# A change to a kernel

A Trainium2 kernel in raw Bass. Each change is traced through the code before it is run; then its result is given, and at the end why.

## The inputs

From the reference program:

~~~python
D_MODEL = 1024
BATCH = 1
SEQ = 512
DEPTH = 1
DEC_BATCH = 8
DEC_SEQ = 1
PAST_LEN = 4096
PAGE_SIZE = 128
D_MIX = D_MODEL
D_POOL = D_MIX // 4
D_CONV = D_MIX // 4
D_LRU = D_MIX // 2
D_IN = D_POOL + 2 * D_CONV + 2 * D_LRU
SPLITS = (D_POOL, D_POOL + D_CONV, D_POOL + 2 * D_CONV, D_POOL + 2 * D_CONV + D_LRU)
POOL_WINDOWS = (2, 4, 8, 16)
N_POOL_GROUPS = len(POOL_WINDOWS)
POOL_GROUP = D_POOL // N_POOL_GROUPS
POOL_BUF = max(POOL_WINDOWS) - 1
CONV_WIDTH = 31
CONV_BUF = CONV_WIDTH - 1
LRU_CONV_WIDTH = 4
LRU_BUF = LRU_CONV_WIDTH - 1
LRU_HEADS = 8
LRU_HEAD_DIM = D_LRU // LRU_HEADS
LRU_C = 8.0
N_EXPERTS = 32
TOP_K = 4
D_FF = D_MODEL
SWIGLU_ALPHA = 1.702
SWIGLU_LIMIT = 7.0
MOE_BLOCK = 128
RMS_EPS = 1e-6
LN_EPS = 1e-5
kernel_name = "hybrid_pool_conformer_rglru_moe_decoder_step"
~~~

The reference program's inputs, by name, type and shape:

~~~text
x_prompt: float32 [1, 512, 1024]
x_sample: float32 [8, 1, 1024]
state_pool: float32 [1, 8, 15, 256]
state_conv: float32 [1, 8, 30, 256]
state_lru_conv: float32 [1, 8, 3, 512]
state_lru_h: float32 [1, 8, 512]
c_prompt: float32 [1, 1024]
c_sample: float32 [8, 1024]
ada_w: float32 [1, 1024, 6144]
ada_b: float32 [1, 6144]
norm1_g: float32 [1, 1024]
w_in: float32 [1, 1024, 1792]
pool_w: float32 [1, 4, 64, 64]
pool_scale: float32 [1, 256]
conv_dw: float32 [1, 31, 256]
conv_b: float32 [1, 256]
conv_ln_g: float32 [1, 256]
conv_ln_b: float32 [1, 256]
lru_conv_w: float32 [1, 4, 512]
lru_conv_b: float32 [1, 512]
lru_wa: float32 [1, 8, 64, 64]
lru_ba: float32 [1, 512]
lru_wx: float32 [1, 8, 64, 64]
lru_bx: float32 [1, 512]
lru_lambda: float32 [1, 512]
w_out: float32 [1, 1024, 1024]
norm2_g: float32 [1, 1024]
router_w: float32 [1, 1024, 32]
router_b: float32 [1, 32]
moe_w_gate: float32 [1, 32, 1024, 1024]
moe_b_gate: float32 [1, 32, 1024]
moe_w_up: float32 [1, 32, 1024, 1024]
moe_b_up: float32 [1, 32, 1024]
moe_w_down: float32 [1, 32, 1024, 1024]
moe_b_down: float32 [1, 32, 1024]
final_g: float32 [1024]
~~~

## The kernel

This version passes the check below. Parts that the changes do not touch are left out, as marked.

~~~python
from contextlib import ExitStack
import concourse.bass as bass
from concourse import mybir
F32 = mybir.dt.float32
F32R = mybir.dt.float32r
I32 = mybir.dt.int32
U32 = mybir.dt.uint32
ALU = mybir.AluOpType
ACT = mybir.ActivationFunctionType
AX = mybir.AxisListType
P = 128
D = 1024
# ... lines 13 to 15 left out
TT = SEQ // P + 1
# ... lines 17 to 23 left out
K_PE = 3
# ... lines 25 to 51 left out
def plan_turns():
    made, turns = set(), [[] for _ in range(E + 1)]
    for s, r in enumerate(ORDER):
# ... lines 55 to 62 left out
    return [[(n,) + t for n, (c, t) in enumerate(flat) if c == s - 1] for s in range(E + 1)], [t for _, t in flat]
# ... lines 64 to 77 left out
def trunk_program(nc, x_prompt, x_sample, state_pool, state_conv, state_lru_conv, state_lru_h, c_prompt, c_sample,
# ... lines 79 to 162 left out
    (x2e, g2b, fgb, bdn, g2s, WT, diag), T0 = place(
        6 * CH * 4, ("x2e", [P, TT, D], F32), ("g2b", [P, D], F32), ("fgb", [P, D], F32), ("bdn", [E, D], F32),
        ("g2s", [NB, D], F32), ("WT", [E, TT, P], F32), ("diag", [P, TT, K_PE, P], F32))
# ... lines 166 to 169 left out
    TAIL = (TT - 1,) + tuple(range(TT - 1))
# ... lines 171 to 177 left out
    with ctx:
        psum = ctx.enter_context(nc.psum_tensor("psum", [P, 8, 512], F32))
# ... lines 180 to 222 left out
        y_a, cur_done, cur_set, units_done = sem("y_a"), sem("cur_done"), sem("cur_set"), sem("units_done")
# ... lines 224 to 228 left out
        sde_done, diag_done, rows_summed = sem("sde_done"), sem("diag_done"), sem("rows_summed")
# ... lines 230 to 294 left out
        def _(sp):
# ... lines 296 to 315 left out
            for i, w in enumerate(WIN_ORDER):
# ... lines 317 to 402 left out
            for i, t in enumerate(TAIL):
# ... lines 404 to 406 left out
            for i, t in enumerate(TAIL):
# ... lines 408 to 413 left out
        def _(g):
            n_chain = [0]
            def link(ins):
                n_chain[0] += 1
                ins.then_inc(pool_chain, 1)
                g.wait_ge(pool_chain, n_chain[0])
# ... lines 420 to 502 left out
            def scatter(s):
                unit = unit_of(ORDER[s])
                for b, w in enumerate(BLOCKS[WIDTH[s]]):
# ... lines 506 to 544 left out
        def _(act):
            ac = nc.scalar
            n_chain = [0]
            def link(ins):
                n_chain[0] += 1
                ins.then_inc(act_chain, 1)
                act.wait_ge(act_chain, n_chain[0])
# ... lines 552 to 718 left out
            ada_rows(7)
            hi(C_WOUT + 3)
            act.wait_ge(tail_ps, 1)
            act.wait_ge(o_split, 4)
            act.wait_ge(oT_done, 4)
            ac.activation(tail[0:23, 0:256], bk[0][0:23, 0:256], ACT.Copy)
            ac.activation(tail[0:38, 256:512], bk[0][0:38, 256:512], ACT.Copy)
            ac.activation(tail[0:11, 512:1024], bk[1][0:11, :], ACT.Copy)
            ac.activation(tail[0:9, 1024:1536], bk[2][0:9, :], ACT.Copy).then_inc(tail_read, 1)
            act.wait_ge(tail_read, 1)
            for dst, src in ((pool_p[0, 0], tail[0:15, 0:256]), (pool_s[0, :, PB - 1, :], tail[15:23, 0:256]),
                             (conv_p[0, 0], tail[0:30, 256:512]), (conv_s[0, :, CB - 1, :], tail[30:38, 256:512]),
                             (lruc_p[0, 0], tail[0:3, 512:1024]), (lruc_s[0, :, LB - 1, :], tail[3:11, 512:1024]),
                             (lruh_p[0], tail[0:1, 1024:1536]), (lruh_s[0], tail[1:9, 1024:1536])):
                act.dma_start(dst, src).then_inc(tail_out, 16)
            def sq2(t, n):
                r = ROWS[t]
                act.wait_ge(x2_done, 2 * t + n + 1)
                link(ac.activation(bk[1][0:r, :], x2[0:r, t, 512 * n:512 * n + 512], ACT.Square,
                                   accum_out=cols[0:r, SSQ2 + 2 * t + n:SSQ2 + 2 * t + n + 1]))
            for t in range(TT):
                r = ROWS[t]
                sq2(t, 0)
                sq2(t, 1)
                c2 = SSQ2 + 2 * t
                link(ac.activation(cols[0:r, c2:c2 + 1], cols[0:r, c2:c2 + 1], ACT.Identity,
                                   bias=cols[0:r, c2 + 1:c2 + 2]))
                ac.activation(cols[0:r, SD2 + t:SD2 + t + 1], cols[0:r, c2:c2 + 1], ACT.Sqrt, scale=1.0 / D,
                              bias=cols[0:r, EPS:EPS + 1]).then_inc(sd2_done, 1)
                act.wait_ge(h2_ready, t + 1)
                act.dma_start(h2_d[t * P:t * P + r, :], h2f[0:r, t % 2, :]).then_inc(h2_spill[t % 2], 16)
                act.wait_ge(h2T_ps, t + 1)
                if t:
                    act.wait_ge(logit_ps, t)
                ac.activation(h2T[:, :, 0:r], psum[:, 2:4, :].rearrange("p a (k r) -> p (a k) r", k=4)[:, :, 0:r],
                              ACT.Copy).then_inc(h2T_done, 1)
            act.wait_ge(exp_in, 1)
            ac.activation(wts[:, :, :], wts[:, :, :], ACT.Exp).then_inc(exp_done, 1)
            act.wait_ge(tail_out, 128)
            def gated(end, banks):
                act.wait_ge(m_used, end)
                for b, bank in enumerate(banks):
                    ac.activation(glu[:, b, 0:bank.shape[1]], bank, ACT.Gelu_apprx_sigmoid).then_inc(glu_done, 1)
            def x_low(x, rows, count):
                act.wait_ge(xt_ps, count)
                ac.activation(x[:, 0:4, 0:rows], bk[6].rearrange("p (k n) -> p k n", k=4)[:, :, 0:rows], ACT.Copy)\
                    .then_inc(xg_a, 1)
            def y_rows(s):
                act.wait_ge(m_used, down_end(s + 1))
                for b, w in enumerate(BLOCKS[WIDTH[s]]):
                    n = blocks_before(s) + b
                    if n >= Y_BUFS:
                        act.wait_ge(y_out[n % Y_BUFS], 16 * (n // Y_BUFS))
                    ac.activation(yst(n % Y_BUFS)[:, 0:8 * w], down_bank(s, b), ACT.Copy).then_inc(y_a, 1)
            def a_turned(blocks, before, q=None):
                for b, w in enumerate(blocks):
                    act.wait_ge(at_ps, before + b + 1 if q is None else q * 2 + (before + b + 1))
                    ac.activation(aT[:, b, 0:w // 16, :].rearrange("p a b -> p (a b)"), bk[T_BANKS[b]][:, 0:8 * w], ACT.Copy)\
                        .then_inc(aT_a, 1)
            act.wait_ge(tables_done, 1)
            x_low(xb, GATHERS[0][1], 1)
            for s in range(E):
                gated(gate_end(s), [bank_of(G_BANKS, s, b) for b in range(len(BLOCKS[WIDTH[s]]))])
                for n, _, rows, x in TURNS[s + 1]:
                    x_low(xt[x], rows, n + 1)
                if s:
                    y_rows(s - 1)
                a_turned(BLOCKS[WIDTH[s]], blocks_before(s))
            act.wait_ge(WT_ps, 1)
            ac.activation(WT[:, 0:4, :].rearrange("p a b -> p (a b)"), bk[0][0:E, :], ACT.Copy)
            ac.activation(WT[:, 4, :], bk[1][0:E, 0:P], ACT.Copy).then_inc(WT_done, 1)
            act.wait_ge(m_used, 12 * E)
            last = ALL_BLOCKS - 1
            act.wait_ge(y_out[last % Y_BUFS], 16 * (last // Y_BUFS))
            ac.activation(yst(last % Y_BUFS), down_bank(E - 1, 0), ACT.Copy).then_inc(y_a, 1)
            def extra(q):
                x_low(xa, P, q + (ALL_TURNS + 1))
                gated(q * 12 + (12 * E + 4), (bk[4], bk[5]))
                a_turned((64, 64), ALL_BLOCKS, q)
                act.wait_ge(m_used, q * 12 + (12 * E + 12))
# ... lines 799 to 810 stand in the diff
                link(ac.activation(sq_e[0:r, :], acc[0:r, i % 2, :], ACT.Square,
                                   accum_out=cols[0:r, SSQ + i:SSQ + i + 1]))
                ac.activation(cols[0:r, RSTD + i:RSTD + i + 1], cols[0:r, SSQ + i:SSQ + i + 1], ACT.Sqrt,
                              scale=1.0 / D, bias=cols[0:r, EPS:EPS + 1]).then_inc(sde_done, 1)
            act.wait_ge(tail_out, 128)
        @block.vector
        def _(dve):
            v = nc.vector
            n_chain = [0]
            def mark(ins):
                n_chain[0] += 1
                ins.then_inc(dve_chain, 1)
                return n_chain[0]
            def link(ins):
                dve.wait_ge(dve_chain, mark(ins))
            def lo(c):
                dve.wait_ge(hi_done, split_no(c) + 1)
                v.tensor_tensor(w_lo[:, SLOT[c], :], raw[:, SLOT[c], :], hi_slot(c).bitcast(F32),
                                ALU.subtract).then_inc(lo_done, 1)
            def constants():
                u, w1, w2, w3 = (cols[:, SP8 + 4 * i:SP8 + 4 * i + 4] for i in (1, 2, 3, 0))
                link(v.tensor_scalar(w1, u, 2.0, None, ALU.add))
                link(v.reciprocal(w1, w1))
                link(v.tensor_tensor(u, u, w1, ALU.mult))
                link(v.tensor_tensor(w1, u, u, ALU.mult))
                link(v.tensor_scalar(w2, w1, 1.0 / 13, 1.0 / 11, ALU.mult, ALU.add))
                for kk in (9, 7, 5, 3, 1):
                    link(v.tensor_tensor(w2, w2, w1, ALU.mult))
                    link(v.tensor_scalar(w2, w2, 1.0 / kk, None, ALU.add))
                link(v.tensor_tensor(u, u, w2, ALU.mult))
                link(v.tensor_scalar(w2, prmT[:, 77:78 + 24:8], -1.0, 0.0, ALU.mult, ALU.max))
                link(v.scalar_tensor_tensor(w3, u, 2.0, w2, ALU.mult, ALU.add))
                link(v.tensor_scalar(sp_m4, w3, -4.0, None, ALU.mult))
                link(v.tensor_scalar(sp_2, w3, 2.0, None, ALU.mult))
                link(v.tensor_scalar(half_ba, prmT[:, 75:76 + 24:8], 0.5, None, ALU.mult))
                v.tensor_scalar(half_bx, prmT[:, 76:77 + 24:8], 0.5, None, ALU.mult).then_inc(lru_cols, 1)
                for m in range(2):
                    link(v.tensor_scalar(rc16[:, m, :], iota1[:, 0:16], cols[:, WCOL + 2 + m:WCOL + 3 + m], None, ALU.min))
                    link(v.reciprocal(rc16[:, m, :], rc16[:, m, :]))
            dve.wait_ge(silu_done, 1)
            v.tensor_tensor(c_all[:, :], c_all[:, :], modA[0:NC, 0:D], ALU.mult).then_inc(cT_ps, 1)
            dve.wait_ge(cT_ps, 2)
            src = bk[4][:, 0:KC * NC].rearrange("p (k c) -> p k c", k=KC)
            v.tensor_copy(cT[:, :, :], src).then_inc(cT_done, 1)
            dve.wait_ge(ss1_done, 1)
            link(v.reciprocal(cols[:, RSTD:RSTD + TT], cols[:, RSTD:RSTD + TT]))
            for t in range(TT):
                r = ROWS[t]
                v.tensor_scalar(x1[0:r, t, :], x1[0:r, t, :], cols[0:r, RSTD + t:RSTD + t + 1], None, ALU.mult)\
                    .then_inc(xn_done, 1)
            dve.wait_ge(prm_done, 1)
            constants()
            dve.wait_ge(modT_ps, 1)
            link(v.tensor_copy(mT[:, :, :], bk[2][:, 0:16 * NC].rearrange("p (a c) -> p a c", a=16)))
            link(v.tensor_scalar(mT[:, 8:16, :], mT[:, 8:16, :], 1.0, None, ALU.add))
            v.tensor_tensor(mT[:, 8:16, :], mT[:, 8:16, :], prmT[:, N1G:N1G + 8].unsqueeze(2).to_broadcast([P, 8, NC]),
                            ALU.mult).then_inc(modT_done, 1)
            dve.wait_ge(modT_done, 1)
            dve.wait_ge(xs_ps, 1)
            link(v.tensor_tensor(hs[:, :, :], bk[5][:, 0:KC * NB].rearrange("p (k b) -> p k b", k=KC),
                                 mT[:, 8:16, 0:NB], ALU.mult))
            link(v.tensor_tensor(hs[:, :, :], hs[:, :, :], mT[:, 0:8, 0:NB], ALU.add))
            link(v.tensor_copy(hT_hi[:, :, SEQ:TOK], hs[:, :, :]))
            link(v.tensor_tensor(hT_lo[:, :, SEQ:TOK], hs[:, :, :], hT_hi[:, :, SEQ:TOK].bitcast(F32), ALU.subtract))
            for k in range(KC):
                dve.wait_ge(h1_act, k + 1)
                link(v.tensor_copy(hT_hi[:, k, 0:SEQ], hf[:, k % 2, 0:SEQ]))
                v.tensor_tensor(hT_lo[:, k, 0:SEQ], hf[:, k % 2, 0:SEQ], hT_hi[:, k, 0:SEQ].bitcast(F32),
                                ALU.subtract).then_inc(hT_done, 1)
            lo(C_WIN)
            dve.wait_ge(hT_done, KC)
            v.tensor_tensor(wdiag[:, :, :, :, :].rearrange("p m g j c -> p (m g j) c"),
                            bk[6][:, 128:192].unsqueeze(2).to_broadcast([P, 64, 32]),
                            id4[:, :].unsqueeze(1).to_broadcast([P, 64, 32]), ALU.mult).then_inc(wdiag_done, 1)
            for i in range(1, 4):
                lo(C_WIN + i)
            def short_conv(m):
                dve.wait_ge(z_ev, (5, 6, 11, 12)[m])
                o = W[:, m % 2, :]
                S = sT_lru[:, m, :].rearrange("p (b r) -> p b r", b=NB)
# ... lines 891 to 1017 left out
            split_conv()
            after_root(2)
            lru_out(2)
            scale_rows(4)
            after_root(3)
            lru_out(3)
            scale_rows(5)
            split_pool()
            for i in range(WOUT):
                lo(C_WOUT + i)
            dve.wait_ge(x2_loaded, 32)
            dve.wait_ge(bc_loaded, 16 * BC_LOADS)
            for t in range(TT):
                r = ROWS[t]
                A2, sh2, g1 = (A2b, sh2b, g1b) if t < TT - 1 else (A2s, sh2s, g1s)
                hf2 = h2f[0:r, t % 2, :]
                if t >= 2:
                    dve.wait_ge(h2T_ps, t - 1)
                    dve.wait_ge(h2_spill[t % 2], 16 * (t // 2))
                wo_wait(dve, t)
                if t == TT - 1:
                    dve.wait_ge(rs_loaded, 80)
                for n in range(2):
                    q = slice(512 * n, 512 * n + 512)
                    if t < TT - 1:
                        link(v.tensor_tensor(hf2[:, q], bk[WO_BANK[t % 2] + n][0:r, :], g1[0:r, q], ALU.mult))
                    else:
                        for j in (2 * n, 2 * n + 1):
                            q4 = slice(256 * j, 256 * j + 256)
                            link(v.tensor_tensor(hf2[:, q4], bk[WO_BANK[0]][32 * j:32 * j + NB, 0:256], g1[0:r, q4],
                                                 ALU.mult))
                    v.tensor_tensor(x2[0:r, t, q], x2[0:r, t, q], hf2[:, q], ALU.add).then_inc(x2_done, 1)
                dve.wait_ge(x2_done, 2 * t + 2)
                sd = cols[0:r, SD2 + t:SD2 + t + 1]
                dve.wait_ge(sd2_done, t + 1)
                link(v.reciprocal(sd, sd))
                link(v.scalar_tensor_tensor(hf2, x2[0:r, t, :], sd, A2[0:r, :], ALU.mult, ALU.mult))
                v.tensor_tensor(hf2, hf2, sh2[0:r, :], ALU.add).then_inc(h2_ready, 1)
                if t == 1:
                    dve.wait_ge(bias_loaded, 128)
                    link(v.tensor_scalar(bias_raw[:, 1, :], bias_raw[:, 1, :], 1.0, None, ALU.add))
                    link(v.tensor_copy(btab[:, :, :], bias_raw[:, :, :]))
                    for q in (slice(E, 2 * E), slice(3 * E, 4 * E)):
                        link(v.tensor_tensor(btab[q, :, :], bias_raw[q, :, :], btab[q, :, :].bitcast(F32), ALU.subtract))
            dve.wait_ge(h2_ready, TT)
            link(v.memset(logit[:, :, :], 0.0))
            dve.wait_ge(logit_ps, TT)
            for t in range(TT):
                r = ROWS[t]
                link(v.tensor_tensor(logit[0:r, t, :], bk[0][0:r, E * t:E * t + E], rbb[0:r, :], ALU.add))
            for t in range(TT):
                link(v.max(v8[:, t, :], logit[:, t, :]))
                link(v.max_index(i8[:, t, :], v8[:, t, :], logit[:, t, :]))
            link(v.tensor_tensor(wts[:, :, :], v8[:, :, 0:K], v8[:, :, 0:1].to_broadcast([P, TT, K]), ALU.subtract))
            v.tensor_copy(i8f[:, :, :], i8[:, :, :]).then_inc(exp_in, 1)
            dve.wait_ge(exp_in, 1)
            link(v.tensor_tensor(hot[:, :, :, :], iota0[:, 0:E].unsqueeze(1).unsqueeze(1).to_broadcast([P, TT, K, E]),
                                 i8f[:, :, 0:K].unsqueeze(3).to_broadcast([P, TT, K, E]), ALU.is_equal))
            link(v.tensor_reduce(mask[:, :, :], hot[:, :, :, :].rearrange("p t j e -> p t e j"), AX.X, ALU.add))
            v.tensor_scalar(mask[:, TT - 1, :], mask[:, TT - 1, :], tri[:, NB:NB + 1], None, ALU.mult)\
                .then_inc(pp_done, 1)
            cnt, xe, base_, lowa, higha, cap, tmp, over_ = (smallE[:, i, :] for i in range(8))
            dve.wait_ge(pp_done, 2)
            link(v.tensor_copy(cnt, bk[5][:, TT * E:TT * E + E]))
            link(v.scalar_tensor_tensor(kcol[:, :], bk[5][0:E, 256:257], 32.0, kcol0[:, :], ALU.mult, ALU.add))
            link(v.scalar_tensor_tensor(krow[:, :], cnt[0:E, :], 32.0, krow0[:, :], ALU.mult, ALU.add))
            v.tensor_scalar(over[:, :], krow[:, :], kcol[:, 0:1], None, ALU.is_lt).then_inc(keys_done, 1)
            link(v.tensor_scalar(under[:, :], krow[:, :], kcol[:, 0:1], None, ALU.is_gt))
            link(v.tensor_reduce(rankc[:, :], under[:, :], AX.X, ALU.add))
            v.tensor_scalar(onehot[:, :], iota0[0:E, 0:E], rankc[:, 0:1], None, ALU.is_equal).then_inc(keys_done, 1)
            link(v.scalar_tensor_tensor(pp[:, :, :], bk[5][:, 0:TT * E].rearrange("p (t e) -> p t e", t=TT), 1.0,
                                        mask[:, :, :], ALU.add, ALU.mult))
            dve.wait_ge(ranks_ps, 1)
            rank = bk[4][:, 0:E]
            link(v.tensor_scalar(tmp, rank, -12.0, 0.0, ALU.add, ALU.min))
            link(v.scalar_tensor_tensor(lowa, rank, 16.0, tmp, ALU.add, ALU.add))
            for r in (4.0, 3.0):
                link(v.tensor_scalar(tmp, rank, r, -2.0, ALU.is_lt, ALU.mult))
                link(v.tensor_tensor(lowa, lowa, tmp, ALU.add))
            link(v.tensor_scalar(lowa, lowa, 64.0, None, ALU.mult))
# ... lines 1098 to 1104 stand in the diff
                link(v.scalar_tensor_tensor(xe, over_, float(P * b), xe, ALU.is_gt, ALU.add))
            link(v.tensor_tensor_scan(base_, ones[:, 0:E], xe, 0.0, ALU.mult, ALU.add))
            link(v.tensor_copy(task_i[:, N_AT:N_AT + 1], base_[0:1, E - 1:E]))
            bx = lambda x: x.unsqueeze(1).to_broadcast([P, XTRA, E])
            iq = iota1[:, 0:XTRA].unsqueeze(2).to_broadcast([P, XTRA, E])
            link(v.tensor_tensor(xsel2[:, :, :], bx(base_), iq, ALU.is_ge))
            link(v.tensor_tensor(base_, base_, xe, ALU.subtract))
            link(v.tensor_scalar(higha, base_, float(P), float(MAIN * P), ALU.mult, ALU.add))
            link(v.tensor_tensor(higha, higha, lowa, ALU.subtract))
            link(v.tensor_tensor(higha, higha, cap, ALU.subtract))
            bc = lambda x: x.unsqueeze(1).to_broadcast([P, TT, E])
            link(v.tensor_tensor(rowm[:, :, :], pp[:, :, :], bc(cap), ALU.is_gt))
            link(v.tensor_tensor(rowm[:, :, :], rowm[:, :, :], bc(higha), ALU.mult))
            link(v.tensor_tensor(rowm[:, :, :], rowm[:, :, :], bc(lowa), ALU.add))
            link(v.scalar_tensor_tensor(rowm[:, :, :], pp[:, :, :], -1.0, rowm[:, :, :], ALU.add, ALU.add))
            link(v.tensor_tensor(hotr[:, :, :, :], hot[:, :, :, :],
                                 rowm[:, :, :].unsqueeze(2).to_broadcast([P, TT, K, E]), ALU.mult))
            link(v.tensor_reduce(choice[:, :, :], hotr[:, :, :, :], AX.X, ALU.add))
            link(v.tensor_copy(rows_i[:, :, :], choice[:, :, :]))
            link(v.tensor_scalar(task_n[:, :, :], rows_i[:, :, :], 7, None, ALU.arith_shift_right))
            link(v.tensor_copy(task_f[:, :, :], task_n[:, :, :]))
            link(v.scalar_tensor_tensor(slot1[:, :, :], task_f[:, :, :], float(-P), choice[:, :, :], ALU.mult, ALU.add))
            link(v.tensor_scalar(slot1[:, :, :], slot1[:, :, :], 1.0, None, ALU.add))
            flat = lambda x: x[:, :, :].rearrange("p t j -> p (t j)").unsqueeze(2)
            link(v.tensor_tensor(slot_hot[:, :, :], iota1[:, :].unsqueeze(1).to_broadcast([P, TT * K, P]),
                                 flat(slot1).to_broadcast([P, TT * K, P]), ALU.is_equal))
            link(v.tensor_tensor(task_hot[:, :, :], iota0[:, :].unsqueeze(1).to_broadcast([P, TT * K, COLS]),
                                 flat(task_f).to_broadcast([P, TT * K, COLS]), ALU.is_equal))
            v.tensor_tensor(task_hot[:, :, :], task_hot[:, :, :],
                            flat(tokv).to_broadcast([P, TT * K, COLS]), ALU.mult).then_inc(slots_done, 1)
            link(v.tensor_tensor(xsel[:, :, :], bx(base_), iq, ALU.is_lt))
            link(v.tensor_tensor(xsel[:, :, :], xsel[:, :, :], xsel2[:, :, :], ALU.mult))
            link(v.tensor_tensor(xsel[:, :, :], xsel[:, :, :], bx(iota0[:, 0:E]), ALU.mult))
            link(v.tensor_reduce(etab[:, E:E + XTRA], xsel[:, :, :], AX.X, ALU.add))
            dve.wait_ge(ids_ps, 1)
            link(v.tensor_copy(etab[:, 0:E], bk[6][:, 0:E]))
            link(v.tensor_copy(task_i[:, 0:E + XTRA], etab[0:1, :]))
            dve.wait_ge(exp_done, 1)
            total = choice[:, :, 0:1]
            link(v.tensor_reduce(total.rearrange("p t a -> p (t a)"), wts[:, :, :], AX.X, ALU.add))
            link(v.reciprocal(total, total))
            link(v.tensor_tensor(wts[:, :, :], wts[:, :, :], total.to_broadcast([P, TT, K]), ALU.mult))
            for t in range(TT):
                w4 = tmpE4[:, :, :]
                link(v.tensor_tensor(w4, hot[:, t, :, :], wts[:, t, :].unsqueeze(2).to_broadcast([P, K, E]), ALU.mult))
                link(v.tensor_reduce(wfull[:, t, :], w4.rearrange("p j e -> p e j"), AX.X, ALU.add))
            dve.wait_ge(idx_ps, 1)
            found = bk[3][:, 0:COLS]
            link(v.tensor_scalar(idx_f[:, :], found, 0.0, 16384.0, ALU.is_equal, ALU.mult))
            link(v.scalar_tensor_tensor(idx_f[:, :], found, -1.0, idx_f[:, :], ALU.add, ALU.add))
            link(v.tensor_copy(sidx[:, :], idx_f[:, :]))
            dve.wait_ge(x2_spill, 16 * TT)
            dve.wait_ge(h2_spill[0], 48)
            dve.wait_ge(h2_spill[1], 32)
            v.tensor_scalar(gidx[:, :], sidx[:, :], 2, None, ALU.arith_shift_right).then_inc(tables_done, 1)
            dve.wait_ge(tables_done, 1)
            for h in range(2):
                for a in range(2):
                    link(v.tensor_scalar(sunit[64 * h:64 * h + 64, :, a], idx_f[64 * a:64 * a + 64, :], 2.0, float(h),
                                         ALU.mult, ALU.add))
            for a in range(2):
                for q in range(4):
                    link(v.tensor_scalar(qunit[32 * q:32 * q + 32, :, a], idx_f[64 * a:64 * a + 32, 0:15], 4.0, float(q),
                                         ALU.mult, ALU.add))
            v.sem_inc(units_done, 1)
            def bias_rows(col):
                v.tensor_tensor(sel[:, :], pmod[:, :], col.to_broadcast([P, P]), ALU.is_equal).then_inc(sel_done, 1)
            def clipped(end, banks):
                dve.wait_ge(m_used, end)
                for b, bank in enumerate(banks):
                    v.tensor_scalar(act_t[:, b, 0:bank.shape[1]], bank, 8.0, -6.0, ALU.min, ALU.max).then_inc(u_done, 1)
            def activate(blocks, before, q=None):
                for b, w in enumerate(blocks):
                    dve.wait_ge(u_done, before + b + 1 if q is None else q * 2 + (before + b + 1))
                    dve.wait_ge(glu_done, before + b + 1 if q is None else q * 2 + (before + b + 1))
                    v.scalar_tensor_tensor(act_t[:, b, 0:8 * w], glu[:, b, 0:8 * w], GLU_MAX, act_t[:, b, 0:8 * w],
                                           ALU.min, ALU.mult).then_inc(act_done, 1)
            def x_high(x, rows, count):
                dve.wait_ge(xt_ps, count)
                v.tensor_copy(x[:, 4:KC, 0:rows], bk[7].rearrange("p (k n) -> p k n", k=4)[:, :, 0:rows]).then_inc(xg_d, 1)
# ... lines 1185 to 1202 left out
            def combine(i, t):
# ... lines 1204 to 1210 left out
                link(v.scalar_tensor_tensor(two(A), two(yrow[i][0:r, K_PE, :]), wts[0:r, t, K_PE:K_PE + 1],
                                            psum[0:r, b:b + 2, :], ALU.mult, ALU.add))
                for j in range(K_PE + 1, K):
# ... lines 1214 to 1223 left out
            for i, t in enumerate(TAIL):
                combine(i, t)
                if i:
                    finish(i - 1, TAIL[i - 1])
            finish(TT - 1, TAIL[TT - 1])
        @block.tensor
        def _(pe):
# ... lines 1231 to 1525 left out
            def down(outs, widths, slot0, full):
                for j in range(4):
                    slot = (slot0 + j) % NBUF
                    pe.wait_ge(m_full[slot], full(j))
                    for size in (64, 32)[::(1, -1)[j % 2]]:
                        for kk in range(2):
                            k = 2 * j + kk
                            for b, (out, w) in enumerate(zip(outs, widths)):
                                n = w // 16
                                if w == size:
                                    last = products(out, w, aT[:, b, k % n, w * (k // n):w * (k // n) + w],
                                                    buf(slot)[:, D * kk:D * kk + D], k == 0, k == KC - 1)
                    last.then_inc(m_used, 1)
            def turn_act(widths):
                for b, w in enumerate(widths):
                    for j in range(w // 16):
                        last = turn(bk[T_BANKS[b]][:, P * j:P * j + P], act_t[:, b, 256 * (j // 2) + j % 2:256 * (j // 2) + 256:2], P)
                    last.then_inc(at_ps, 1)
            def parts_of(s):
                w, at_ = WIDTH[s], 64 * (unit_of(ORDER[s]) % 2)
                if w == 2:
                    return [(xa, at_)]
                return [(xb, 0), (xb, 64), (xc, 0)][:len(BLOCKS[w])]
            def full_at(c0):
                return lambda j: 16 * ((c0 + j) // NBUF + 1)
            turn_rows(0, GATHERS[0][1], 16, None, None)
            for s in range(E):
                c0, widths, before = first_chunk(s), BLOCKS[WIDTH[s]], blocks_before(s)
                pe.wait_ge(sel_done, s + 1)
                pe.wait_ge(xg_a, turns_before(s))
                pe.wait_ge(xg_d, turns_before(s))
                if s >= 3:
                    pe.wait_ge(y_a, blocks_before(s - 2))
                project(0, [bank_of(G_BANKS, s, b) for b in range(len(widths))], widths, parts_of(s), c0, full_at(c0))
                if s >= 2:
                    pe.wait_ge(y_a, blocks_before(s - 1))
                if s:
                    pe.wait_ge(aT_a, before)
                project(1, [bank_of(U_BANKS, s, b) for b in range(len(widths))], widths, parts_of(s), c0 + 4, full_at(c0 + 4))
                for n, _, rows, _ in TURNS[s + 1]:
                    turn_rows(n % 2, rows, 16 * (n // 2 + 1), before if before else None, n)
                if s:
                    pe.wait_ge(glu_done, before + len(widths))
                    down([down_bank(s - 1, b) for b in range(len(BLOCKS[WIDTH[s - 1]]))], BLOCKS[WIDTH[s - 1]],
                         c0 + 8, full_at(c0 + 8))
                pe.wait_ge(act_done, before + len(widths))
                pe.wait_ge(xg_a, turns_before(s + 1))
                pe.wait_ge(xg_d, turns_before(s + 1))
                turn_act(widths)
            for t in range(TT):
                out = bk[0][0:E, t * P:t * P + P] if t < 4 else bk[1][0:E, 0:P]
                last = turn(out, wfull[:, t, :], P)
            last.then_inc(WT_ps, 1)
            pe.wait_ge(y_a, ALL_BLOCKS - 1)
            pe.wait_ge(aT_a, ALL_BLOCKS)
            c0 = first_chunk(E)
            down([down_bank(E - 1, 0)], (64,), c0, full_at(c0))
            def extra(q):
                def full(c):
                    def count(j):
                        slot = (12 + c + j) % NBUF
                        return q * 16 + 16 * (-(-(12 * E - slot) // NBUF) + 1)
                    return count
                pe.wait_ge(y_a, q * 2 + ALL_BLOCKS)
                turn_rows(0, P, q * 16 + 16 * (len(range(0, ALL_TURNS, 2)) + 1), q * 2 + ALL_BLOCKS, q + ALL_TURNS)
                pe.wait_ge(xg_a, q + (ALL_TURNS + 1))
                pe.wait_ge(xg_d, q + (ALL_TURNS + 1))
                pe.wait_ge(sel_done, q + (E + 1))
                both = [(xa, 0), (xa, 64)]
                project(0, (bk[4], bk[5]), (64, 64), both, 12, full(0))
                project(1, (bk[0], bk[1]), (64, 64), both, 16, full(4))
                pe.wait_ge(act_done, q * 2 + (ALL_BLOCKS + 2))
                turn_act((64, 64))
                pe.wait_ge(aT_a, q * 2 + (ALL_BLOCKS + 2))
                down((bk[2], bk[3]), (64, 64), 20, full(8))
            pe.wait_ge(WT_done, 1)
            extras(pe, extra)
            def tail_out_banks(i):
                return [bk[2 * (i % 4) + n][0:ROWS[TAIL[i]], :] for n in range(2)]
            def bias_sums(i):
                t = TAIL[i]
                for n in range(2):
# ... lines 1608 to 1613 stand in the diff
            for i, t in enumerate(TAIL):
                r = ROWS[t]
                if i == 4:
                    pe.wait_ge(acc_done, 1)
                    bias_sums(i)
                pe.wait_ge(fetched[i], 16)
                for n in range(2):
                    for j in range(K_PE):
                        last = mm(tail_out_banks(i)[n], diag[0:r, i, j, 0:r], yrow[i][0:r, j, 512 * n:512 * n + 512],
                                  start=False, stop=(j == K_PE - 1))
                last.then_inc(yb_ps, 1)
_INS = ["x_prompt", "x_sample", "state_pool", "state_conv", "state_lru_conv", "state_lru_h", "c_prompt", "c_sample",
        "ada_w", "ada_b", "norm1_g", "w_in", "pool_w", "pool_scale", "conv_dw", "conv_b", "conv_ln_g", "conv_ln_b",
        "lru_conv_w", "lru_conv_b", "lru_wa", "lru_ba", "lru_wx", "lru_bx", "lru_lambda", "w_out", "norm2_g",
        "router_w", "router_b", "moe_w_gate", "moe_b_gate", "moe_w_up", "moe_b_up", "moe_w_down", "moe_b_down",
        "final_g"]
_OUTS = [(1, SEQ, D), (NB, 1, D), (1, 1, PB, D_POOL), (1, 1, CB, D_CONV), (1, 1, LB, D_LRU), (1, 1, D_LRU),
         (1, NB, PB, D_POOL), (1, NB, CB, D_CONV), (1, NB, LB, D_LRU), (1, NB, D_LRU)]
def kernel(**inputs):
    import numpy as np
    import concourse.bacc as bacc
    from concourse.bass_utils import run_bass_kernel_spmd
    nc = bacc.Bacc("TRN2", target_bir_lowering=False, num_devices=1)
    arrays, args = {}, []
    for name in _INS:
        a = np.ascontiguousarray(inputs[name])
        arrays[f"in_{name}"] = a
        args.append(nc.dram_tensor(f"in_{name}", a.shape, F32, kind="ExternalInput").ap())
    for i, shape in enumerate(_OUTS):
        args.append(nc.dram_tensor(f"out_{i}", shape, F32, kind="ExternalOutput").ap())
    trunk_program(nc, *args)
    r = run_bass_kernel_spmd(nc, [arrays], core_ids=[0])
    return tuple(r.results[0][f"out_{i}"] for i in range(len(_OUTS)))
~~~

## The check

Each version is built for the chip and then run in the instruction-level simulator with its race detector on. The run must end, and the outputs must be finite and agree with the reference within bounds. A version can fail by a data race, a semaphore race, a deadlock, NaN or inf, wrong values, a read of memory that it has not written, or a refusal by the build. The simulator fills memory that was never written with NaN and refuses most reads of bytes that still belong to an earlier tile.

## Change 1, to the kernel above

~~~diff
--- before.py
+++ after.py
@@ -799,12 +799,15 @@
                 for b in range(2):
                     act.wait_ge(y_out[X_BUFS[b]], q * 16 + 16 * y_uses(X_BUFS[b]))
                     ac.activation(yst(X_BUFS[b]), bk[2 + b], ACT.Copy).then_inc(y_a, 1)
-            for i, t in enumerate(TAIL):
+            def diagonals(i, t):
                 r = ROWS[t]
                 for j in range(K_PE):
                     ac.activation(diag[0:r, i, j, 0:r], ident[0:r, 0:r], ACT.Copy, scale=wts[0:r, t, j:j + 1])\
                         .then_inc(diag_done, 1)
+            for i in range(TT - 1):
+                diagonals(i, TAIL[i])
             extras(act, extra)
+            diagonals(TT - 1, TAIL[TT - 1])
             for i, t in enumerate(TAIL):
                 r = ROWS[t]
                 act.wait_ge(acc_done, i + 1)
@@ -1098,7 +1101,7 @@
             link(v.tensor_scalar(cap, rank, 2.0, 2.0, ALU.is_ge, ALU.mult))
             for r in (4.0, 8.0, 12.0):
                 link(v.scalar_tensor_tensor(cap, rank, r, cap, ALU.is_lt, ALU.add))
-            link(v.tensor_scalar(cap, cap, 32.0, None, ALU.mult))
+            link(v.tensor_scalar(cap, cap, 32.0, -20.0, ALU.mult, ALU.add))
             link(v.tensor_tensor(over_, cnt, cap, ALU.subtract))
             link(v.tensor_scalar(xe, over_, 0.0, None, ALU.is_gt))
             for b in range(1, 4):
@@ -1608,6 +1611,7 @@
                     mm(tail_out_banks(i)[n], WT[:, t, 0:ROWS[t]], bdn[:, 512 * n:512 * n + 512], start=True, stop=False)
             pe.wait_ge(e_loaded, 16 * (TT + 4))
             pe.wait_ge(y_a, ALL_BLOCKS)
+            pe.wait_ge(diag_done, K_PE * (TT - 1) + 1)
             for i in range(4):
                 bias_sums(i)
             pe.wait_ge(diag_done, K_PE * TT)
~~~

### Trace

1. The hunks, in order.
- Hunk 1 (ScalarE): the `diag` loop becomes `diagonals(i, t)`. Tiles i = 0 to TT-2 stay before `extras(act, extra)` and tile TT-1 moves after it. It touches `diag[:, i]`, `ident`, `wts` and `diag_done`.
- Hunk 2 (VectorE): `cap` becomes `cap*32 - 20`. It feeds `over_`, `xe`, `base_`, `higha`, `rowm` and `task_i[N_AT]`.
- Hunk 3 (TensorE): `pe.wait_ge(diag_done, K_PE * (TT - 1) + 1)` is added before `bias_sums`, which write banks 0 to 7.

2. Numbers. TT = 512/128 + 1 = 5, K_PE = 3, TAIL = (4, 0, 1, 2, 3). `diag_done` reaches 12 before `extras` (i = 0..3, t = 4, 0, 1, 2). It reaches 13, 14 and 15 after `extras` (i = 4, t = 3). The total is 15, which matches `K_PE * TT`. The new wait is 3*4 + 1 = 13, the first increment after the extras.

3. Hunk 2 values, before the -20.
- Ranks 0 and 1: (0+1+1+1)*32 = 96.
- Ranks 2 and 3: (2+3)*32 = 160.
- Ranks 4 to 7: 128. Ranks 8 to 11: 96. Ranks 12 to 31: 64.
- The sum is 192 + 320 + 512 + 384 + 1280 = 2688.

The new caps are 76, 140, 108, 76 and 44, with sum 2688 - 640 = 2048. The tokens number 512 + 8 = 520, with 4 choices each, so 2080 rows. Since 2080 > 2048, some expert overflows for any input, `xe` is nonzero, and at least one `extra(q)` runs. The extra path is certain after this change.

4. Do the smaller caps keep the row map sound? For `pp <= cap` the row is `pp - 1 + lowa`, a shorter part of the same main region. For `pp > cap`, `higha` is `base_*P + MAIN*P - lowa - cap`, so the row is `base_*128 + MAIN*128 + (pp - cap - 1)`. The same `cap` enters `over_`, `is_gt` and `higha`, so overflow rows start at the expert's first extra task. Unfilled slots get 16383 from `is_equal` 0 times 16384 minus 1, as for any short expert. `xe` counts at most 4 tasks, or 512 rows, and the overflow is at most 520 - 44 = 476. XTRA and `extras` are left out, so the table bound cannot be checked. The two-op `tensor_scalar` form already appears with immediates on SBUF, and the instruction stays inside `link`.

5. Can the moved diagonals deadlock? ScalarE's `extra(q)` waits on `xt_ps`, `m_used`, `at_ps` and `y_out`. TensorE produces the first three inside `extras(pe, extra)`, which comes before the new wait. `diagonals(4, 3)` has no wait. The `acc_done` wait comes after it on ScalarE, so 13 and 15 are reached without `yb_ps`. There is no cycle.

6. Reads and writes of the moved block. `wts` is normalised on VectorE before `tables_done`, and ScalarE passed `act.wait_ge(tables_done, 1)` long before. `diag[:, 4]` is a separate region from i = 0..3. Its reader, the `mm` at i = 4, stays behind `pe.wait_ge(diag_done, K_PE * TT)`.

7. Which hazard does the extra path open? With N extras, the last `down((bk[2], bk[3]), ...)` fills banks 2 and 3, and ScalarE reads them in `ac.activation(yst(X_BUFS[b]), bk[2 + b], ACT.Copy)`. `bias_sums(1)` writes `bk[2]` and `bk[3]` with `start=True`. `pe.wait_ge(y_a, ALL_BLOCKS)` covers only the main blocks, so it leaves this open.

8. Does 13 close it? Increment 13 is attached to an activation issued after both copies on ScalarE. The Trainium skill, page "PSUM — Partial Sum Buffer", states that the ScalarE queue is strict FIFO and that an increment attached to an engine instruction fires at its completion. The thirteenth increment therefore follows the copies of banks 2 and 3. A wait of 12 would have been met before the extras. All increments come from one engine in order, so 13 has one meaning.

9. Remaining banks in the last extra.
- Banks 4 and 5 (ScalarE `gated`) and banks 0 and 1 (VectorE `clipped`) are read before `act_done`, which TensorE awaits at `q * 2 + (ALL_BLOCKS + 2)`.
- Banks 6 and 7 are covered by the `xg_a` and `xg_d` waits.
- `T_BANKS` reads are covered by `aT_a`.
- Between extras, `pe.wait_ge(y_a, q * 2 + ALL_BLOCKS)` protects banks 2 and 3.

The extra code on the Sync and GpSimd queues, and part of VectorE's, is left out.

10. Weighing. Hunk 2 forces extras, and hunks 1 and 3 order the one exposed bank reuse. The riskiest access is `bias_sums(1)` writing banks 2 and 3 after the last extra's copies. It is closed by the wait on `diag_done` at 13. The residual risk is a race in unprinted extra-path code or an overrun of XTRA, and neither shows in the printed lines. The forecast is a pass.

Verdict before the run: it passes the check (chance of passing: 66 in 100).

### Result

The version passed the check.

## Why change 1 passed

A near version failed with a data race:

~~~text
PsumBankConflict: PSUM bank conflict (core 0): Activation READ(psum) and the earlier PE WRITE(psum) both use PSUM bank 2, partitions 0-31, and nothing orders them: the earlier instruction is PE instruction #7019 and engine Activation is only synchronized with PE instructions through #7016.
Prior Instruction I-10637 :  PE Matmult out=[dt.float32@psum_set+1024:[[4096, 128], [1, 512]]] in=[dt.float32@bdn_176_set:[[1024, 32], [1, 512]], dt.float32@WT_178_set:[[640, 32], [1, 128]]] start_tensor_calc=True stop_tensor_calc=False tile_size=(32, 128) tile_position=(0, 0) 
[cut]
~~~

From that version to this one:

~~~diff
--- before.py
+++ after.py
@@ -800,10 +800,13 @@
                     act.wait_ge(y_out[X_BUFS[b]], q * 16 + 16 * y_uses(X_BUFS[b]))
                     ac.activation(yst(X_BUFS[b]), bk[2 + b], ACT.Copy).then_inc(y_a, 1)
-            for i, t in enumerate(TAIL):
+            def diagonals(i, t):
                 r = ROWS[t]
                 for j in range(K_PE):
                     ac.activation(diag[0:r, i, j, 0:r], ident[0:r, 0:r], ACT.Copy, scale=wts[0:r, t, j:j + 1])\
                         .then_inc(diag_done, 1)
+            for i in range(TT - 1):
+                diagonals(i, TAIL[i])
             extras(act, extra)
+            diagonals(TT - 1, TAIL[TT - 1])
             for i, t in enumerate(TAIL):
                 r = ROWS[t]
@@ -1609,4 +1612,5 @@
             pe.wait_ge(e_loaded, 16 * (TT + 4))
             pe.wait_ge(y_a, ALL_BLOCKS)
+            pe.wait_ge(diag_done, K_PE * (TT - 1) + 1)
             for i in range(4):
                 bias_sums(i)
~~~

The smaller `cap` makes the extra path certain. The caps sum to 2688 - 32*20 = 2048, and 520 tokens times 4 choices give 2080 rows.

In each `extra(q)`, ScalarE copies `bk[2 + b]` after TensorE's `down((bk[2], bk[3]), ...)`. TensorE then runs `bias_sums(1)`, which writes banks 2 and 3. Its old guard, `pe.wait_ge(y_a, ALL_BLOCKS)`, counts only the main blocks.

The near version kept all 15 `diag_done` increments before `extras(act, extra)` and had no later guard. Its message shows a ScalarE read of bank 2 unordered against matmul I-10637, which has inputs `bdn` and `WT` and `start_tensor_calc=True`. Its offset 1024 is 2*512, so this is `bias_sums(1)` with n = 0. The read is not printed, but the printed code leaves one candidate: the main blocks' copies are covered by `y_a` at `ALL_BLOCKS` and the `T_BANKS` reads by `aT_a`, so the unguarded ScalarE read of bank 2 is the `bk[2 + b]` copy with b = 0 in the last extra.

The Trainium skill, page "PSUM — Partial Sum Buffer", gives the rule: two engines on one bank and quadrant need a semaphore between them. It also states that ScalarE's queue is strict FIFO and that an attached increment fires at completion.

Now 12 increments come before the extras and 3 after them. `pe.wait_ge(diag_done, K_PE * (TT - 1) + 1)` waits for 13, which is attached to an activation behind both copies.

In the original kernel the larger caps likely left the extra path idle, which would have kept the fault hidden; no run shows the extra count. The chip: not run.

The trace in hindsight. The forecast was right. Steps 7 and 8 decided it: they found the reuse of banks 2 and 3 by `bias_sums(1)` and closed it with the wait at 13.

Step 4 rested on the left-out `XTRA` and `extras`. Step 9 rested on left-out Sync, GpSimd and VectorE extra code. The pass settles both doubts for these inputs in the simulator: no overrun and no race. Other routings were not run.

To carry over. When a change makes a data-dependent block such as `extras` run, check whether the fixed-count waits after it, like `y_a` at `ALL_BLOCKS`, also cover that block's last PSUM reads. A replacement wait must ask for a value that only an increment attached to the last of those reads or to a later engine instruction or explicit drain on the reading engine, or one issued behind such a drain or from an engine that has waited for such an increment, can supply.
